# A change to a kernel

A Trainium2 kernel in raw Bass. Each change is traced through the code before it is run; then its result is given, and at the end why.

## The inputs

From the reference program:

~~~python
D_MODEL = 1024
BATCH = 1
SEQ = 256
DEPTH = 2
GRID_W = 64
CTX_LEN = 256
HEAD_DIM = 64
ROPE_BASE = 10000.0
NORM_EPS = 1e-6
GN_EPS = 1e-5
NEG_INF = -1e30
NA_HEADS = D_MODEL // HEAD_DIM // 2
NA_ROWS = 8
NA_COLS = 16
RET_HEADS = D_MODEL // HEAD_DIM // 2
RET_CHUNK = 128
W_A = NA_HEADS * HEAD_DIM
W_B = RET_HEADS * HEAD_DIM
AB_SPLITS = (W_A, 2 * W_A, 3 * W_A, 3 * W_A + W_B, 3 * W_A + 2 * W_B, 3 * W_A + 3 * W_B)
AB_IN = 3 * W_A + 4 * W_B
AB_OUT = W_A + W_B
SWA_Q_HEADS = D_MODEL // HEAD_DIM
SWA_KV_HEADS = 4
SWA_WINDOW = 128
SWA_Q_W = SWA_Q_HEADS * HEAD_DIM
SWA_KV_W = SWA_KV_HEADS * HEAD_DIM
SWA_IN = SWA_Q_W + 2 * SWA_KV_W
SWA_OUT = SWA_Q_W
PEER_HEADS = 8
PEER_KEYS = 128
PEER_EXPERTS = PEER_KEYS * PEER_KEYS
PEER_TOPK = 16
PEER_QDIM = 256
PEER_BLOCK = 128
kernel_name = 'hybrid_na_retention_swa_peer'
_drawn_inputs = setup_inputs
def setup_inputs(seed: int = 0) -> dict:
    key = jax.random.key(seed)
    ks = jax.random.split(key, 24)
    f32 = jnp.float32
    n_even = (DEPTH + 1) // 2
    n_odd = DEPTH // 2
    nrm = lambda k, shape, s: jax.random.normal(k, shape, f32) * s
    base_decay = jnp.log(-jnp.log1p(-jnp.power(2.0, -5.0 - jnp.arange(RET_HEADS, dtype=f32))))
    return {
        'x': nrm(ks[0], (BATCH, SEQ, D_MODEL), 1.0),
        'c': nrm(ks[1], (BATCH, D_MODEL), 1.0),
        'ctx': nrm(ks[2], (BATCH, CTX_LEN, D_MODEL), 1.0),
        'c_ctx': nrm(ks[3], (D_MODEL,), 1.0),
        'mod_w': nrm(ks[4], (DEPTH, D_MODEL, 6 * D_MODEL), D_MODEL ** -0.5),
        'mod_b': nrm(ks[5], (DEPTH, 6 * D_MODEL), 0.02),
        'norm1_g': 1.0 + nrm(ks[6], (DEPTH, D_MODEL), 0.02),
        'norm2_g': 1.0 + nrm(ks[7], (DEPTH, D_MODEL), 0.02),
        'ab_w_in': nrm(ks[8], (n_even, D_MODEL, AB_IN), D_MODEL ** -0.5),
        'ab_w_out': nrm(ks[9], (n_even, AB_OUT, D_MODEL), AB_OUT ** -0.5),
        'na_q_norm': 1.0 + nrm(ks[10], (n_even, HEAD_DIM), 0.02),
        'na_k_norm': 1.0 + nrm(ks[11], (n_even, HEAD_DIM), 0.02),
        'na_rpb': nrm(ks[12], (n_even, NA_HEADS, 2 * NA_ROWS - 1, 2 * NA_COLS - 1), 0.1),
        'ret_log_decay': base_decay[None, None, :] + nrm(ks[13], (n_even, 2, RET_HEADS), 0.05),
        'swa_w_in': nrm(ks[14], (n_odd, D_MODEL, SWA_IN), D_MODEL ** -0.5),
        'swa_w_out': nrm(ks[15], (n_odd, SWA_OUT, D_MODEL), SWA_OUT ** -0.5),
        'swa_q_norm': 1.0 + nrm(ks[16], (n_odd, HEAD_DIM), 0.02),
        'swa_k_norm': 1.0 + nrm(ks[17], (n_odd, HEAD_DIM), 0.02),
        'swa_sink': nrm(ks[18], (n_odd, SWA_Q_HEADS), 0.5),
        'peer_w_q': nrm(ks[19], (DEPTH, D_MODEL, PEER_HEADS * PEER_QDIM), D_MODEL ** -0.5),
        'peer_sub_keys': nrm(ks[20], (DEPTH, PEER_HEADS, 2, PEER_KEYS, PEER_QDIM // 2), (PEER_QDIM // 2) ** -0.5),
        'peer_u': nrm(ks[21], (DEPTH, PEER_EXPERTS, D_MODEL), D_MODEL ** -0.5),
        'peer_v': nrm(ks[22], (DEPTH, PEER_EXPERTS, D_MODEL), 0.5),
    }
def setup_inputs(seed=0):
    import zlib
    import numpy as np
    out = dict(_drawn_inputs(seed))
    spreads = {}
    factors = {'na_q_norm': 5.492,
     'na_k_norm': 4.765,
     'na_rpb': 3.386,
     'swa_q_norm': 8.0,
     'swa_k_norm': 8.0,
     'swa_sink': 8.0}
    for name, (base, spread) in spreads.items():
        noise = np.random.default_rng([zlib.crc32(name.encode()), seed]).standard_normal(out[name].shape)
        drawn = base * np.exp(spread * noise) if base else spread * noise
        out[name] = __import__('jax').numpy.asarray(drawn.astype(out[name].dtype))
    for name, factor in factors.items():
        out[name] = (out[name] * factor).astype(out[name].dtype)
    return out
~~~

## The kernel

This version passes the check below. Parts that the changes do not touch are left out, as marked.

~~~python
from contextlib import ExitStack
import numpy as np
import concourse.bass as bass
from concourse import mybir
ALU = mybir.AluOpType
ACT = mybir.ActivationFunctionType
AX = mybir.AxisListType.X
F32 = mybir.dt.float32
U32 = mybir.dt.uint32
P = 128
D = 1024
KC = D // P
TOK = 256
NT = 2 * TOK // P
HD = 64
GRID_W = 64
NA_ROWS, NA_COLS = 8, 16
WINDOW = 128
NEG = -1e30
LOWEST = -3.4e38
HEADS0 = 8
HEADS1, KV1 = 16, 4
BLK = 512
NW = 3
PH = 8
TOPK = 16
NU = 8
NV = 4
NR = 4
T_ID = 0
T_ROPE = T_ID + P
T_DIST = T_ROPE + 2 * 96
T_MASK = T_DIST + 2 * TOK
T_IOTA = T_MASK + 2 * TOK
T_END = T_IOTA + TOPK
def constant_table():
    t = np.zeros((P, T_END), np.float32)
    t[:, T_ID:T_ID + P] = np.eye(P)
    tok = np.arange(TOK)
    nf = HD // 4
    inv = np.power(10000.0, -np.arange(nf) / nf)
    ang = np.concatenate([(tok // GRID_W)[:, None] * inv, (tok % GRID_W)[:, None] * inv], axis=1)
    rope = np.concatenate([np.cos(ang), -np.sin(ang), np.sin(ang)], axis=1)
    t[:, T_ROPE:T_DIST] = rope.reshape(2, P, 96).transpose(1, 0, 2).reshape(P, 192)
    i, j = np.arange(TOK)[None, :], np.arange(TOK)[:, None]
    t[:, T_DIST:T_MASK] = (i - j).reshape(2, P, TOK).transpose(1, 0, 2).reshape(P, 2 * TOK)
    out = np.abs(i - j) > WINDOW
    t[:, T_MASK:T_IOTA] = np.where(out, NEG, 0.0).reshape(2, P, TOK).transpose(1, 0, 2).reshape(P, 2 * TOK)
    t[:, T_IOTA:] = np.arange(TOPK)
    return t
def bias_places():
    rows = TOK // GRID_W
    kr = min(NA_ROWS, rows)
    t = np.arange(TOK)
    r, c = t // GRID_W, t % GRID_W
    r0 = np.clip(r - kr // 2, 0, rows - kr)
    c0 = np.clip(c - NA_COLS // 2, 0, GRID_W - NA_COLS)
    dr = r[None, :] - r[:, None] + NA_ROWS - 1
    dc = c[None, :] - c[:, None] + NA_COLS - 1
    inside = ((r[None] >= r0[:, None]) & (r[None] < r0[:, None] + kr)
              & (c[None] >= c0[:, None]) & (c[None] < c0[:, None] + NA_COLS))
    return dr, np.where(inside, dc, 2 * NA_COLS - 1)
def spread(costs, first, last):
    total, at, out = sum(costs), 0.0, []
    for c in costs:
        out.append(first + int(at / total * (last - first)))
        at += c
    return out
def backbone(nc, a, out):
    with ExitStack() as ctx:
        def sb(name, shape, dt=F32):
            return ctx.enter_context(nc.sbuf_tensor(name, shape, dt))
        def sem(name):
            return ctx.enter_context(nc.semaphore(name))
        PASS = [(0, [2, 3]), (0, [0, 1]), (1, [0]), (1, [1])]
        NORM = [(0, [2, 3]), (0, [0, 1]), (1, [2, 3]), (1, [0]), (1, [1])]
        KIND0 = ["q", "k", "v", "rq", "rk", "rv", "gate"]
        UNITS, U_OF = [], []
        for l, tl in NORM:
# ... lines 80 to 87 left out
        NORMED, TURNED = ("q", "k", "kv"), ("q", "k", "kv", "rq", "rk")
        normed = [sum(u[3] in NORMED for u in UNITS[:n]) for n in range(len(UNITS) + 1)]
        turned = [sum(u[3] in TURNED for u in UNITS[:n]) for n in range(len(UNITS) + 1)]
        ITEMS, I_OF = [], []
# ... lines 92 to 95 left out
        XN_OF = np.cumsum([0] + [len(tl) for _, tl in NORM]).tolist()
        T_OF = np.cumsum([0] + [len(tl) for _, tl in PASS]).tolist()
        TILE = [(l, t) for l, tl in PASS for t in tl]
        RET = [0, HEADS0, 3 * HEADS0]
        RMS = {k: n for n, k in enumerate([("n1", 0), ("n2", 0), ("n1", 1), ("n2", 1), ("n1", 2), ("n1", 3),
                                           ("n1", 4), ("n2", 2), ("n2", 3)])}
        ROW = {k: n for n, k in enumerate([(p, w) for p in range(4) for w in ("g1", "g2", "A2", "sh2")
                                           if (p, w) != (3, "g2")])}
        VEC = {"g1": 2, "sh2": 3, "A2": 4, "g2": 5}
        X = sb("resid", [P, NT, D])
        W = sb("wring", [P, NW, 2048])
        G2 = sb("g2_rows", [P, 2, D])
        TB = sb("table", [P, T_END])
        VC = sb("vec_cols", [P, P])
        MC = [sb(f"mod_cols{l}", [P, 48, 2]) for l in range(2)]
        SC = sb("silu_c", [P, 2, KC])
        gains = sb("gains", [P, 4, HD])
        LG = sb("log_gamma", [P, 4, 16])
# ... lines 114 to 118 left out
        TOPV = sb("top_vals", [P, 3, 16, TOPK])
        TOPI = sb("top_idx", [P, 3, 16, TOPK], U32)
        spare = sb("spare", [P, 2, P])
        IDX = sb("idx", [P, NR, TOPK], U32)
        BEST = sb("best", [P, NR, TOPK])
        EXPS = sb("exps", [P, NR, TOPK])
        EZ = sb("exp_sum", [P, 3, NR])
        ri = sb("route_idx", [P, 3, TOPK], U32)
        rf = sb("route_idx_f", [P, 4, TOPK])
        rc = sb("route_cand", [P, 2, TOPK * TOPK])
        av_ = sb("act_w", [P, 3, 2, TOPK])
        diag = sb("diag", [P, NV, P])
        TMP = sb("tmp", [P, 512])
        UB = sb("u_rows", [P, NU, D])
        VB = sb("v_rows", [P, NV, D])
        H2 = sb("h2", [P, 3, D])
        AR = sb("arena", [P, 18432])
        PS = ctx.enter_context(nc.psum_tensor("ps", [P, 8, 512], F32))
        ident = TB[:, T_ID:T_ID + P]
        def view(a0, n, pattern, **k):
            return AR[:, a0:a0 + n].rearrange(pattern, **k)
        QA = view(0, 2048, "p (w c n) -> p w c n", w=2, c=4)
        KA = view(2048, 4096, "p (w c n) -> p w c n", w=2, c=4)
        VA = view(6144, 4096, "p (w t n) -> p w t n", w=2, t=NT)
        SK = view(0, 2048, "p (h n) -> p h n", h=16)
# ... lines 144 to 146 left out
        O = view(10240, 2048, "p (t n) -> p t n", t=2)
        XN = O
        HT = view(12288, 2048, "p (k n) -> p k n", k=KC)
        M0 = 14336
        SQ = view(M0, 1024, "p (b n) -> p b n", b=2)
        QN = view(M0 + 1024, 1024, "p (b n) -> p b n", b=2)
        T1, T2 = AR[:, M0 + 2048:M0 + 2560], AR[:, M0 + 2560:M0 + 3072]
        PB = view(M0, 1024, "p (b n) -> p b n", b=2)
        PT = view(M0 + 1024, 1024, "p (b k n) -> p b k n", b=2, k=4)
        NB = view(M0 + 3072, 1024, "p (b t n) -> p b t n", b=2, t=2)
        ST = view(M0, 2048, "p (b w n) -> p b w n", b=2, w=2)
        DC = view(M0 + 2048, 1024, "p (w n) -> p w n", w=2)
        DT = view(M0 + 3072, 1024, "p (w n) -> p w n", w=2)
        OC = view(M0, 1024, "p (t n) -> p t n", t=2)
        G1 = AR[:, M0:M0 + 1024]
        YT = view(M0 + 1024, 1024, "p (b n) -> p b n", b=2)
        ROWS2 = view(M0 + 2048, 2048, "p (w n) -> p w n", w=2)
        MR = AR[0:2, M0 + 2048:M0 + 3072].rearrange("p (b n) -> p b n", b=2)
        QTB = view(M0, 512, "p (b n) -> p b n", b=2)
# ... lines 166 to 182 left out
        pq_mm, pq_ev, ps_mm, tp_done = sem("pq_mm"), sem("pq_ev"), sem("ps_mm"), sem("tp_done")
        routed, exps_done = sem("routed"), sem("exps_done")
        u_in = [sem(f"u_in{i}") for i in range(NU)]
        v_in = [sem(f"v_in{i}") for i in range(NV)]
        u_dot, act_done, w_ready = sem("u_dot"), sem("gelu_done"), sem("w_ready")
        dg_ready, v_used, tile_added, st_out = sem("diag_ready"), sem("v_used"), sem("tile_added"), sem("st_out")
        blocks = []
        def group(kind, l, n, b, split, freed):
            for half in range(2):
                blocks.append(((kind, n, b, half), kind, l, b, split, half, freed[half]))
        for n in range(12):
            group("mod", 0, 0, n, "C", [(mod_mm, 2 * n + 1), (mod_mm, 2 * n + 2)])
        def in_groups(j):
            u0, u1 = U_OF[j]
            for g in dict.fromkeys(UNITS[u][1] for u in range(u0, u1)):
                last = max(u for u in range(u0, u1) if UNITS[u][1] == g)
                group("in", NORM[j][0], j, g, "K", [(pr_half, last + 1), (pr_mm, last + 1)])
        def out_groups(p):
            nt, o0 = len(PASS[p][1]), 2 * T_OF[p]
            for b in range(2):
                group("out", PASS[p][0], p, b, "K", [(op_half, o0 + nt * (b + 1)), (op_mm, o0 + nt * (b + 1))])
            for b in range(4):
                group("wq", PASS[p][0], p, b, "C", [(pq_mm, 16 * p + 4 * b + 2), (pq_mm, 16 * p + 4 * b + 4)])
# ... lines 206 to 216 left out
        def w_wait(eng, key):
            n = place[key]
            eng.wait_ge(w_in[n % NW], 16 * (n // NW + 1))
            return W[:, n % NW, :]
        def c_norm(j):
            return [2.0] + [0.5 * len(NORM[j][1])] * 4
        def c_proj(j):
            u0, u1 = U_OF[j]
            return [7.2] * (u1 - u0) + [0.5] * 2
        def c_attn(p):
            i0, i1 = I_OF[p]
            return [2.9] * (i1 - i0) + [1.0] * 2
        def c_ret(p):
            return [4.0] * (HEADS0 + 1) + [2.0]
        def c_out(p):
            nt = len(PASS[p][1])
            return [1.8] + [0.5] * (2 * nt) + [6.8] * (2 * nt)
        def c_prep(p):
            nt = len(PASS[p][1])
            return [1.8] * 3 + [2.5] + [0.5] * (2 * nt) + [1.95 * nt] * 16 + [0.5]
        def table_of(*parts):
            out = {}
            for costs, first, last in parts:
                for s in spread(costs, first, last):
                    out[s] = out.get(s, 0) + 1
            return out
        S1 = TOPK * 8
        c1 = c_norm(1) + c_proj(1) + c_attn(1) + c_ret(1) + c_out(1) + c_prep(1)
        c3 = c_attn(3) + c_out(3) + c_prep(3)
        WINDOWS = [(0, 4), (4, 6)]
        READY = [3 + 1 + 2 * len(tl) + 5 for _, tl in PASS]
        BESIDE = {0: table_of((c_prep(0)[READY[0]:], 1, 19), (c1, 19, 14 * TOPK + 8),
                              ([3.4] * 24 + [1.0], 2 * S1, 3 * S1), (c_norm(2) + c_proj(2), 3 * S1, 3 * S1 + 24),
                              (c_norm(3) + c_proj(3), 3 * S1 + 26, 4 * S1 - 10)),
                  4: table_of((c_prep(2)[READY[2]:], 4 * S1 + 1, 4 * S1 + 13), (c3, 4 * S1 + 13, 4 * S1 + 6 * TOPK + 8))}
        def chain(*steps):
            for s in steps:
                yield from s
        def ready(p, steps):
            for _ in range(READY[p]):
                next(steps)
            return steps
        def steps_at(T0, slot, steps):
            for _ in range(BESIDE[T0].get(slot, 0)):
                next(steps)
        block = ctx.enter_context(nc.Block())
        @block.sync
        def _(sp):
            sp.dma_start(TB[:, :], a["table"]).then_inc(ld_tab, 16)
            sm = W[:, 2, :]
            sp.dma_start(sm[0:96, 0:P], a["mod_b"].rearrange("l (j p) -> (l j) p", p=P)).then_inc(ld_row, 16)
            sp.dma_start(sm[96:112, 0:P], a["norm1_g"].rearrange("l (j p) -> (l j) p", p=P)).then_inc(ld_row, 16)
            sp.dma_start(sm[112:128, 0:P], a["norm2_g"].rearrange("l (j p) -> (l j) p", p=P)).then_inc(ld_row, 16)
            sp.dma_start(sm[0:8, P:2 * P], a["c"].rearrange("b (j p) -> (b j) p", p=P)).then_inc(ld_row, 16)
            sp.dma_start(sm[8:16, P:2 * P], a["c_ctx"].rearrange("(j p) -> j p", p=P)).then_inc(ld_row, 16)
            src = {"mod": lambda l: a["mod_w"][l], "in": lambda l: (a["ab_w_in"], a["swa_w_in"])[l][0],
                   "out": lambda l: (a["ab_w_out"], a["swa_w_out"])[l][0], "wq": lambda l: a["peer_w_q"][l]}
            for n, (_, kind, l, b, split, half, _) in enumerate(blocks):
                if n == 2:
                    sp.wait_ge(setup_t, 2)
                if n >= NW:
                    sp.wait_ge(*blocks[n - NW][6])
                w = src[kind](l)
                if split == "K":
                    w = w[half * 512:(half + 1) * 512, b * BLK:(b + 1) * BLK]
                else:
                    w = w[:, b * BLK + half * 256:b * BLK + (half + 1) * 256]
                cols = 512 if split == "K" else 256
                sp.dma_start(W[:, n % NW, :].rearrange("p (k n) -> p k n", n=cols),
                             w.rearrange("(k p) n -> p k n", p=P)).then_inc(w_in[n % NW], 16)
            sp.wait_ge(tile_added, len(TILE))
            sp.dma_start(out.rearrange("b (t p) d -> p (b t) d", p=P), X[:, 0:2, :]).then_inc(st_out, 16)
            sp.wait_ge(st_out, 16)
        @block.gpsimd
        def _(pool):
            def gather(table, g, j, ring, nring, landed):
                nc.gpsimd.indirect_dma_start(
                    out=ring[:, j % nring, :], out_offset=None, in_=table,
                    in_offset=bass.IndirectOffsetOnAxis(ap=IDX[:, g % NR, j:j + 1], axis=0))\
                    .then_inc(landed[j % nring], 16)
            for T0, T1_ in WINDOWS:
                l = TILE[T0][0]
                for g in range(8 * T0, 8 * T1_ + 1):
                    if g < 8 * T1_:
                        pool.wait_ge(routed, g + 1)
                    for j in range(TOPK):
                        if g < 8 * T1_:
                            if TOPK * g + j >= NU:
                                pool.wait_ge(u_dot, TOPK * g + j - NU + 1)
                            gather(a[f"peer_u{l}"], g, j, UB, NU, u_in)
                        if g > 8 * T0:
                            if TOPK * (g - 1) + j >= NV:
                                pool.wait_ge(v_used, TOPK * (g - 1) + j - NV + 1)
                            gather(a[f"peer_v{l}"], g - 1, j, VB, NV, v_in)
        @block.tensor
        def _(pe):
            def turn(dst, src, n=P):
                return nc.tensor.transpose(dst, src, ident[0:n, 0:n])
            def ada(l):
                for b in range(12):
                    for half in range(2):
                        w = w_wait(pe, ("mod", l, b, half)).rearrange("p (k n) -> p k n", n=256)
                        for k in range(KC):
                            mm = nc.tensor.matmul(PS[0:2, b % 2, half * 256:(half + 1) * 256], SC[:, :, k], w[:, k, :],
                                                  start=k == 0, stop=k == KC - 1)
                        mm.then_inc(mod_mm, 1)
                        if half == 0 and b >= 1:
                            mod_turn(l, b - 1)
                        yield
                mod_turn(l, 11)
                yield
            def mod_turn(l, b):
                if l == 1 and b == 0:
                    pe.wait_ge(row_ev, ROW[1, "sh2"] + 1)
                pe.wait_ge(mod_row, 12 * l + b + 1)
                for jj in range(4):
                    j = 4 * b + jj
                    mm = turn(PS[:, 5, 2 * j:2 * j + 2], MR[:, b % 2, jj * P:(jj + 1) * P], 2)
                mm.then_inc(mod_tr, 1)
            def row(p, which):
                l, tl = PASS[p]
                c, v, n = tl[0] // 2, VEC[which], ROW[p, which]
                pe.wait_ge(mc_done, l + 1)
                if n:
                    pe.wait_ge(row_ev, n)
                for k in range(KC):
                    mm = nc.tensor.matmul(PS[:, 4 + k // 4, (k % 4) * P:(k % 4 + 1) * P],
                                          MC[l][:, v * KC + k, c:c + 1].broadcast_to([P, P]), ident, start=True, stop=True)
                mm.then_inc(row_mm, 1)
            def norm1(j):
                yield
                tl = NORM[j][1]
                nt = len(tl)
                pe.wait_ge(n1_xn, XN_OF[j + 1])
                pe.wait_ge(*[(mc_done, 1), (tp_done, 16), (tp_done, 32), (pr_ev, turned[U_OF[2][1]]),
                             (pr_ev, turned[U_OF[3][1]])][j])
                for m in range(4):
                    u = 4 * j + m
                    if m >= 2:
                        pe.wait_ge(n1_ev, u - 1)
                    for kk in range(2):
                        for e in range(nt):
                            mm = turn(PS[:, 2 + m % 2, (kk * nt + e) * P:(kk * nt + e + 1) * P],
# ... lines 360 to 362 left out
            def proj(j):
# ... lines 364 to 368 left out
                for u in range(u0, u1 + 2):
# ... lines 370 to 379 left out
                    m = u - 2
                    if m >= u0 and UNITS[m][3] in TURNED:
                        n = turned[m]
                        pe.wait_ge(pr_qn, n + 1)
# ... lines 384 to 491 left out
                    for half in range(2):
                        w = w_wait(pe, ("out", p, b, half)).rearrange("p (k n) -> p k n", n=512)
                        for k in range(4):
                            mm = nc.tensor.matmul(PS[:, u % 2, :], HT[:, 4 * half + k, (t % 2) * P:(t % 2 + 1) * P], w[:, k, :],
                                                  start=half + k == 0, stop=half + k == 4)
                        mm.then_inc((op_half, op_mm)[half], 1)
                    yield
            def prep(p):
                l, tl = PASS[p]
                nt, t0 = len(tl), T_OF[p]
                for which in ("g2", "A2", "sh2"):
                    if (p, which) in ROW:
                        row(p, which)
                    yield
                yield
                pe.wait_ge(op_x, 2 * (t0 + nt))
                for n in range(2 * nt):
                    t, q = t0 + n // 2, n % 2
                    pe.wait_ge(n2_h, t + 1)
                    if n >= 2:
                        pe.wait_ge(n2_ev, 2 * t0 + n - 1)
                    for c in range(4):
                        mm = turn(PS[:, 2 + n % 2, c * P:(c + 1) * P], H2[:, t % 3, (4 * q + c) * P:(4 * q + c + 1) * P])
                    mm.then_inc(n2_tr, 1)
                    yield
                pe.wait_ge(n2_ev, 2 * (t0 + nt))
                pe.wait_ge(sk_in, 16 * min(p + 1, 3))
                lo = (tl[0] % 2) * P
                for hp in range(17):
                    if hp < 16:
                        n = 16 * p + hp
                        w = w_wait(pe, ("wq", p, hp // 4, hp % 4 // 2)).rearrange("p (k n) -> p k n", n=256)
                        if hp >= 2:
                            pe.wait_ge(pq_ev, n - 1)
                        for k in range(KC):
                            mm = nc.tensor.matmul(PS[:, hp % 2, 0:nt * P], w[:, k, (hp % 2) * P:(hp % 2 + 1) * P],
                                                  HT[:, k, lo:lo + nt * P], start=k == 0, stop=k == KC - 1)
                        mm.then_inc(pq_mm, 1)
                    if hp >= 1:
                        m = hp - 1
                        pe.wait_ge(pq_ev, 16 * p + m + 1)
                        if m >= 2:
                            pe.wait_ge(tp_done, 16 * p + m - 1)
                        for e in range(nt):
                            mm = nc.tensor.matmul(PS[:, 2 + m % 2, e * P:(e + 1) * P], QTB[:, m % 2, e * P:(e + 1) * P],
                                                  SK[:, m, :], start=True, stop=True)
                        mm.then_inc(ps_mm, 1)
                    yield
            def gathers(T0, T1_, steps):
                for slot in range(S1 * T0, S1 * T1_ + TOPK):
                    steps_at(T0, slot, steps)
                    s = slot - TOPK
                    if s < S1 * T0:
                        continue
                    if s % S1 == 0 and s:
                        pe.wait_ge(tile_added, s // S1)
                    j = s % TOPK
                    pe.wait_ge(v_in[j % NV], 16 * (s // NV + 1))
                    pe.wait_ge(dg_ready, s + 1)
                    for e in range(2):
                        mm = nc.tensor.matmul(PS[:, 6 + e, :], diag[:, j % NV, :], VB[:, j % NV, e * 512:(e + 1) * 512],
                                              start=s % S1 == 0, stop=s % S1 == S1 - 1, skip_group_check=True)
                    mm.then_inc(v_used, 1)
                assert next(steps, "end") == "end"
            pe.wait_ge(ld_tab, 16)
            pe.wait_ge(ld_row, 80)
            turn(PS[:, 6, 0:P], W[:, 2, 0:P]).then_inc(setup_t, 1)
            turn(PS[:, 7, 0:16], W[0:16, 2, P:2 * P], 16).then_inc(setup_t, 1)
            pe.wait_ge(setup_sc, 1)
            for _ in chain(ada(0), norm1(0), proj(0), attn(0), ret(0), outp(0)):
                pass
            rest = ready(0, prep(0))
            gathers(0, 4, chain(rest, norm1(1), proj(1), attn(1), ret(1), outp(1), prep(1),
                                ada(1), norm1(2), proj(2), norm1(3), proj(3)))
            for _ in chain(norm1(4), proj(4), attn(2), outp(2)):
                pass
            rest = ready(2, prep(2))
            gathers(4, 6, chain(rest, attn(3), outp(3), prep(3)))
        @block.scalar
        def _(act):
            def load_bias(h):
                act.dma_start(NB[:, h % 2, :, :], a["nab"][h].rearrange("(t p) n -> p t n", p=P)).then_inc(nb_in[h % 2], 16)
            def root(which, n, tl):
                act.wait_ge(n_ms, RMS[which, n] + 1)
                lo, hi = tl[0], tl[-1] + 1
                nc.scalar.activation(st[:, 2, lo:hi], st[:, 1, lo:hi], ACT.Sqrt).then_inc(n_rt, 1)
            def ada(l):
                for n in range(25):
                    b = n // 2
                    if n % 2:
                        act.wait_ge(mod_mm, 24 * l + n + 1)
                        if b >= 2:
                            act.wait_ge(mod_tr, 12 * l + b - 1)
                        nc.scalar.activation(MR[:, b % 2, :], PS[0:2, b % 2, :], ACT.Copy).then_inc(mod_row, 1)
                    yield
            def norm1(j):
                l, tl = NORM[j]
                root("n1", j, tl)
                act.wait_ge(n_rs, RMS["n1", j] + 1)
                for t in tl:
                    nc.scalar.activation(XN[:, t % 2, :], X[:, t, :], ACT.Copy, scale=st[:, 3, t:t + 1]).then_inc(n1_xn, 1)
                yield
                for m in range(4):
                    yield
            def proj(j):
                u0, u1 = U_OF[j]
                for u in range(u0, u1 + 2):
                    if u < u1 and UNITS[u][3] in NORMED:
                        n = normed[u]
                        wd = 256 if UNITS[u][3] == "kv" else 512
                        act.wait_ge(pr_mm, u + 1)
                        if n >= 2:
                            act.wait_ge(pr_ms, n - 1)
                        if UNITS[u][0] == 1 and turned[u] >= 2:
                            act.wait_ge(pr_qn, turned[u] - 1)
                        nc.scalar.activation(SQ[:, n % 2, 0:wd], PS[:, (0, 1, 4)[u % 3], 0:wd], ACT.Square).then_inc(pr_sq, 1)
                    m = u - 1
                    if u0 <= m < u1 and UNITS[m][3] in NORMED:
                        n = normed[m]
                        act.wait_ge(pr_ms, n + 1)
                        nc.scalar.activation(nst[:, n % 2, 1, :], nst[:, n % 2, 0, :], ACT.Sqrt).then_inc(pr_rt, 1)
                    m = u - 2
                    if m >= u0 and UNITS[m][3] in TURNED:
                        l, g, t, kind = UNITS[m]
                        n = turned[m]
# ... lines 617 to 626 left out
            def attn(p):
# ... lines 628 to 638 left out
                for i in range(i0, i1 + 2):
                    if i < i1:
# ... lines 641 to 643 left out
                        if i - 2 >= i0:
                            act.wait_ge(at_tr, i - 1)
                        if p == 1 and t == 0 and 1 <= h < HEADS0 - 1:
                            load_bias(h + 1)
                        if l == 1:
# ... lines 649 to 667 left out
                            nc.scalar.activation(DT[:, 1, :], dist, ACT.Exp, scale=LG[:, 1, 8 + h:9 + h],
                                                 bias=LG[:, 2, 8 + h:9 + h]).then_inc(rt_exp, 1)
                    yield
                act.wait_ge(rt_var, p + 1)
                nc.scalar.activation(gst[:, 2, :, :], gst[:, 1, :, :], ACT.Sqrt).then_inc(rt_sd, 1)
                yield
            def outp(p):
                l, tl = PASS[p]
                nt, t0 = len(tl), T_OF[p]
                yield
                for n in range(2 * nt):
                    t, q = tl[n // 2], n % 2
                    act.wait_ge(op_tr, 2 * t0 + n + 1)
                    if n == 0 and p < 3:
                        act.dma_start(SK, a["subk"][l]).then_inc(sk_in, 16)
                    nc.scalar.activation(HT[:, 4 * q:4 * q + 4, (t % 2) * P:(t % 2 + 1) * P],
                                         PS[:, 2 + n % 2, :].rearrange("p (c n) -> p c n", c=4), ACT.Copy).then_inc(op_ev, 1)
                    yield
                for u in range(2 * nt):
                    yield
            def prep(p):
                l, tl = PASS[p]
                nt, t0 = len(tl), T_OF[p]
                for _ in range(3):
                    yield
                root("n2", p, tl)
                yield
                for n in range(2 * nt):
                    t, q = tl[n // 2], n % 2
                    act.wait_ge(n2_tr, 2 * t0 + n + 1)
                    nc.scalar.activation(HT[:, 4 * q:4 * q + 4, (t % 2) * P:(t % 2 + 1) * P],
                                         PS[:, 2 + n % 2, :].rearrange("p (c n) -> p c n", c=4), ACT.Copy).then_inc(n2_ev, 1)
                    yield
                for hp in range(17):
                    if hp < 16:
                        act.wait_ge(pq_mm, 16 * p + hp + 1)
                        if hp >= 2:
                            act.wait_ge(ps_mm, 16 * p + hp - 1)
                        nc.scalar.activation(QTB[:, hp % 2, 0:nt * P], PS[:, hp % 2, 0:nt * P], ACT.Copy).then_inc(pq_ev, 1)
                    yield
            def exps(g):
                act.wait_ge(routed, g + 1)
                if g >= NR:
                    act.wait_ge(w_ready, g - NR + 1)
                nc.scalar.activation(EXPS[:, g % NR, :], BEST[:, g % NR, :], ACT.Exp, bias=EZ[:, 0, g % NR:g % NR + 1],
                                     accum_out=EZ[:, 1, g % NR:g % NR + 1]).then_inc(exps_done, 1)
            def gathers(T0, T1_, steps):
                exps(8 * T0)
                exps(8 * T0 + 1)
                for slot in range(S1 * T0, S1 * T1_ + TOPK):
                    s = slot - TOPK
                    g, j = divmod(s, TOPK)
                    if s >= S1 * T0 and j == 0:
                        act.wait_ge(u_dot, s + TOPK)
                        nc.scalar.activation(av_[:, 1, g % 2, :], av_[:, 0, g % 2, :], ACT.Gelu).then_inc(act_done, 1)
                    steps_at(T0, slot, steps)
                    if s < S1 * T0:
                        continue
                    if j == 0:
                        act.wait_ge(w_ready, g + 1)
                    if s >= NV:
                        act.wait_ge(v_used, s - NV + 1)
                    nc.scalar.activation(diag[:, j % NV, :], ident, ACT.Copy, scale=av_[:, 2, g % 2, j:j + 1]).then_inc(dg_ready, 1)
                    if j == TOPK - 1 and g + 2 < 8 * T1_:
                        exps(g + 2)
                assert next(steps, "end") == "end"
            act.dma_start(X[:, 0:2, :], a["x"].rearrange("b (t p) d -> p (b t) d", p=P)).then_inc(ld_x, 16)
            act.dma_start(X[:, 2:4, :], a["ctx"].rearrange("b (t p) d -> p (b t) d", p=P)).then_inc(ld_x, 16)
            for n, name in enumerate(["na_q_norm", "na_k_norm", "swa_q_norm", "swa_k_norm"]):
                act.dma_start(gains[:, n, :], a[name].broadcast_to([P, HD])).then_inc(ld_g, 16)
            act.dma_start(LG[:, 3, :], a["ret_log_decay"].rearrange("a b c -> a (b c)").broadcast_to([P, 16])).then_inc(ld_g, 16)
            act.dma_start(sink[:, 0, :], a["swa_sink"].broadcast_to([P, HEADS1])).then_inc(ld_g, 16)
            act.wait_ge(setup_t, 2)
            nc.scalar.activation(SC[:, :, :], PS[:, 7, 0:16].rearrange("p (c k) -> p c k", c=2), ACT.Silu).then_inc(setup_sc, 1)
            act.wait_ge(ld_g, 96)
            nc.scalar.activation(LG[:, 0, :], LG[:, 3, :], ACT.Exp).then_inc(lg_e, 1)
            act.wait_ge(ld_x, 32)
            for _ in chain(ada(0), norm1(0), proj(0), attn(0), ret(0), outp(0)):
                pass
            rest = ready(0, prep(0))
            gathers(0, 4, chain(rest, norm1(1), proj(1), attn(1), ret(1), outp(1), prep(1),
                                ada(1), norm1(2), proj(2), norm1(3), proj(3)))
            for _ in chain(norm1(4), proj(4), attn(2), outp(2)):
                pass
            rest = ready(2, prep(2))
            gathers(4, 6, chain(rest, attn(3), outp(3), prep(3)))
        @block.vector
        def _(v):
            count = [0]
            def link(ins):
                count[0] += 1
                ins.then_inc(dv, 1)
                v.wait_ge(dv, count[0])
            def rms(which, n, tl, junk):
                for t in tl:
                    ins = nc.vector.tensor_tensor_reduce(junk(t), X[:, t, :], X[:, t, :], 1.0, 0.0, ALU.mult, ALU.add,
                                                         st[:, 0, t:t + 1])
                link(ins)
                lo, hi = tl[0], tl[-1] + 1
                nc.vector.tensor_scalar(st[:, 1, lo:hi], st[:, 0, lo:hi], 1.0 / D, 1e-6, ALU.mult, ALU.add).then_inc(n_ms, 1)
                v.wait_ge(n_rt, RMS[which, n] + 1)
                nc.vector.reciprocal(st[:, 3, lo:hi], st[:, 2, lo:hi]).then_inc(n_rs, 1)
                v.wait_ge(n_rs, RMS[which, n] + 1)
            def row(dst, p, which):
                n = ROW[p, which]
                v.wait_ge(row_mm, n + 1)
                nc.vector.tensor_copy(dst, PS[:, 4:6, :].rearrange("p b n -> p (b n)")).then_inc(row_ev, 1)
            def mod_cols(l):
                v.wait_ge(mod_tr, 12 * (l + 1))
                link(nc.vector.tensor_tensor(MC[l][:, :, :], PS[:, 5, 0:96].rearrange("p (j c) -> p j c", c=2),
                                             VC[:, 48 * l:48 * l + 48].unsqueeze(2).broadcast_to([P, 48, 2]), ALU.add))
                for at, gn in ((8, 96 + 8 * l), (32, 112 + 8 * l)):
                    ins = nc.vector.scalar_tensor_tensor(
                        out=MC[l][:, at:at + 8, :], in0=MC[l][:, at:at + 8, :], scalar=1.0,
                        in1=VC[:, gn:gn + 8].unsqueeze(2).broadcast_to([P, 8, 2]), op0=ALU.add, op1=ALU.mult)
                ins.then_inc(mc_done, 1)
            def ada(l):
                for _ in range(24):
                    yield
                mod_cols(l)
                yield
# ... lines 789 to 805 left out
            def part_a(u):
                n = normed[u]
                nh = 4 if UNITS[u][3] == "kv" else 8
                v.wait_ge(pr_sq, n + 1)
                if nh < 8:
                    nc.vector.memset(nst[:, n % 2, 2, nh:8], 1.0)
                link(nc.vector.tensor_reduce(nst[:, n % 2, 2, 0:nh], SQ[:, n % 2, 0:nh * HD].rearrange("p (h d) -> p h d", d=HD),
                                             AX, ALU.add))
                nc.vector.tensor_scalar(nst[:, n % 2, 0, :], nst[:, n % 2, 2, :], 1.0 / HD, 1e-6, ALU.mult, ALU.add)\
                  .then_inc(pr_ms, 1)
            def free_psum(u, ins):
                ins.then_inc(pr_free, 1)
                v.wait_ge(pr_free, u + 1)
            def heads(x):
                return x.rearrange("p (h d) -> p h d", d=HD)
            def rotated(src, nh, t):
                r0 = T_ROPE + 96 * t
                cos = TB[:, r0:r0 + 32].unsqueeze(1).unsqueeze(1).broadcast_to([P, nh, 2, 32])
                nsin = TB[:, r0 + 32:r0 + 64].unsqueeze(1).broadcast_to([P, nh, 32])
                sin = TB[:, r0 + 64:r0 + 96].unsqueeze(1).broadcast_to([P, nh, 32])
                s4 = src.rearrange("p (h e d) -> p h e d", e=2, d=32)
                t1 = T1[:, 0:nh * HD].rearrange("p (h e d) -> p h e d", e=2, d=32)
                t2 = T2[:, 0:nh * HD].rearrange("p (h e d) -> p h e d", e=2, d=32)
                nc.vector.tensor_tensor(t1, s4, cos, ALU.mult)
                nc.vector.tensor_tensor(t2[:, :, 0, :], s4[:, :, 1, :], nsin, ALU.mult)
                return nc.vector.tensor_tensor(t2[:, :, 1, :], s4[:, :, 0, :], sin, ALU.mult)
# ... lines 832 to 884 left out
            def proj(j):
                u0, u1 = U_OF[j]
                for u in range(u0, u1 + 2):
                    if u < u1 and UNITS[u][3] in NORMED:
                        part_a(u)
                    if u0 <= u - 1 < u1:
                        part_b(u - 1)
                    yield
# ... lines 893 to 923 left out
            def decay_arg(p, h):
                dist = TB[:, T_DIST:T_DIST + 2 * TOK]
                n = HEADS0 * p + h
                if n >= 1:
                    v.wait_ge(rt_exp, n)
                nc.vector.tensor_scalar(DT[:, 0, :], dist, 0.0, LG[:, 0, h:h + 1], ALU.max, ALU.mult)
                link(nc.vector.tensor_scalar(DT[:, 1, :], dist, 0.0, LG[:, 1, 8 + h:9 + h], ALU.min, ALU.mult))
                nc.vector.tensor_tensor(DT[:, 0, :], DT[:, 0, :], DT[:, 1, :], ALU.add).then_inc(rt_arg, 1)
# ... lines 932 to 988 left out
            def prep(p):
# ... lines 990 to 1001 left out
                if t0 + nt > 3:
                    v.wait_ge(u_dot, S1 * (t0 + nt - 3))
                rms("n2", p, tl, lambda t: H2[:, (t0 + tl.index(t)) % 3, :])
                for e, t in enumerate(tl):
# ... lines 1006 to 1034 left out
            def route(g):
                T, h = divmod(g, 8)
                vals, idx = TOPV[:, T % 3, 2 * h:2 * h + 2, :], TOPI[:, T % 3, 2 * h:2 * h + 2, :]
                best = BEST[:, g % NR, :]
                if g >= 1:
                    v.wait_ge(routed, g)
                if g >= NR:
                    v.wait_ge(exps_done, g - NR + 1)
                    v.wait_ge(v_used, TOPK * (g - NR + 1))
                nc.vector.tensor_copy(rf[:, 0:2, :], idx)
                cand = rc[:, 0, :].rearrange("p (i j) -> p i j", j=TOPK)
                link(nc.vector.tensor_tensor(cand, vals[:, 0, :].unsqueeze(2).broadcast_to([P, TOPK, TOPK]),
                                             vals[:, 1, :].unsqueeze(1).broadcast_to([P, TOPK, TOPK]), ALU.add))
                link(nc.vector.max(best[:, 0:8], rc[:, 0, :]))
                nc.vector.tensor_scalar(EZ[:, 0, g % NR:g % NR + 1], best[:, 0:1], -1.0, None, ALU.mult)
                nc.vector.max_index(ri[:, 0, 0:8], best[:, 0:8], rc[:, 0, :])
                link(nc.vector.match_replace(rc[:, 1, :], best[:, 0:8], rc[:, 0, :], LOWEST))
                link(nc.vector.max(best[:, 8:16], rc[:, 1, :]))
                link(nc.vector.max_index(ri[:, 0, 8:16], best[:, 8:16], rc[:, 1, :]))
                nc.vector.tensor_single_scalar(ri[:, 1, :], ri[:, 0, :], 4, ALU.logical_shift_right)
                link(nc.vector.tensor_single_scalar(ri[:, 2, :], ri[:, 0, :], TOPK - 1, ALU.bitwise_and))
                link(nc.vector.tensor_copy(rf[:, 2:4, :], ri[:, 1:3, :]))
                for p in range(2):
                    oh = rc[:, p, :].rearrange("p (s k) -> p s k", k=TOPK)
                    ins = nc.vector.tensor_tensor(oh, rf[:, 2 + p, :].unsqueeze(2).broadcast_to([P, TOPK, TOPK]),
                                                  TB[:, T_IOTA:T_END].unsqueeze(1).broadcast_to([P, TOPK, TOPK]), ALU.is_equal)
                link(ins)
                for p in range(2):
                    oh = rc[:, p, :].rearrange("p (s k) -> p s k", k=TOPK)
                    ins = nc.vector.tensor_tensor(oh, oh, rf[:, p, :].unsqueeze(1).broadcast_to([P, TOPK, TOPK]), ALU.mult)
                link(ins)
                link(nc.vector.tensor_reduce(rf[:, 2:4, :], rc[:, :, :].rearrange("p b (s k) -> p b s k", k=TOPK), AX, ALU.add))
                nc.vector.scalar_tensor_tensor(out=IDX[:, g % NR, :], in0=rf[:, 2, :], scalar=float(P), in1=rf[:, 3, :],
                                               op0=ALU.mult, op1=ALU.add).then_inc(routed, 1)
            def weigh(g):
                v.wait_ge(exps_done, g + 1)
                link(nc.vector.reciprocal(EZ[:, 2, g % NR:g % NR + 1], EZ[:, 1, g % NR:g % NR + 1]))
                v.wait_ge(act_done, g + 1)
                if g >= 2:
                    v.wait_ge(dg_ready, TOPK * (g - 1))
                nc.vector.scalar_tensor_tensor(out=av_[:, 2, g % 2, :], in0=av_[:, 1, g % 2, :], scalar=EZ[:, 2, g % NR:g % NR + 1],
                                               in1=EXPS[:, g % NR, :], op0=ALU.mult, op1=ALU.mult).then_inc(w_ready, 1)
            def add_tile(T):
                t = TILE[T][1]
                v.wait_ge(v_used, S1 * (T + 1))
                for e in range(2):
                    cols = slice(e * 512, (e + 1) * 512)
                    link(nc.vector.tensor_tensor(TMP[:, :], PS[:, 6 + e, :], G2[:, (0, 0, 1, 1, 0, 0)[T], cols], ALU.mult))
                    ins = nc.vector.tensor_tensor(X[:, t, cols], X[:, t, cols], TMP[:, :], ALU.add)
                    if e == 0:
                        link(ins)
                ins.then_inc(tile_added, 1)
                v.wait_ge(tile_added, T + 1)
            def gathers(T0, T1_, steps):
                route(8 * T0)
                route(8 * T0 + 1)
                for slot in range(S1 * T0, S1 * T1_ + TOPK):
                    steps_at(T0, slot, steps)
                    if slot >= S1 * T1_:
                        continue
                    g, j = divmod(slot, TOPK)
                    v.wait_ge(u_in[j % NU], 16 * (slot // NU + 1))
                    if j == 0 and g >= 2:
                        v.wait_ge(act_done, g - 1)
                    nc.vector.tensor_tensor_reduce(UB[:, j % NU, :], UB[:, j % NU, :], H2[:, g // 8 % 3, :], 1.0, 0.0,
                                                   ALU.mult, ALU.add, av_[:, 0, g % 2, j:j + 1]).then_inc(u_dot, 1)
                    if j == TOPK - 1:
                        weigh(g)
                        if g % 8 == 0 and g > 8 * T0:
                            add_tile(g // 8 - 1)
                        if g + 2 < 8 * T1_:
                            route(g + 2)
                assert next(steps, "end") == "end"
                add_tile(T1_ - 1)
            v.wait_ge(setup_t, 1)
            link(nc.vector.tensor_copy(VC[:, :], PS[:, 6, 0:P]))
            v.wait_ge(lg_e, 1)
            link(nc.vector.tensor_scalar(LG[:, 1, :], LG[:, 0, :], 1.0, None, ALU.mult))
            link(nc.vector.tensor_scalar(LG[:, 2, :], LG[:, 0, :], -float(TOK), None, ALU.mult))
            link(nc.vector.tensor_scalar(LG[:, 0, :], LG[:, 0, :], -1.0, None, ALU.mult))
            nc.vector.tensor_scalar(sink[:, 1, :], sink[:, 0, :], -1.0, None, ALU.mult).then_inc(lg_done, 1)
            v.wait_ge(ld_x, 32)
            v.wait_ge(ld_g, 96)
            n0 = norm1(0)
            next(n0)
            mod_cols(0)
            for _ in chain(n0, proj(0), attn(0), ret(0), outp(0)):
                pass
            rest = ready(0, prep(0))
            gathers(0, 4, chain(rest, norm1(1), proj(1), attn(1), ret(1), outp(1), prep(1),
                                ada(1), norm1(2), proj(2), norm1(3), proj(3)))
            for _ in chain(norm1(4), proj(4), attn(2), outp(2)):
                pass
            rest = ready(2, prep(2))
            gathers(4, 6, chain(rest, attn(3), outp(3), prep(3)))
_INS = ["x", "c", "ctx", "c_ctx", "mod_w", "mod_b", "norm1_g", "norm2_g", "ab_w_in", "ab_w_out", "na_q_norm",
        "na_k_norm", "ret_log_decay", "swa_w_in", "swa_w_out", "swa_q_norm", "swa_k_norm", "swa_sink",
        "peer_w_q"]
def kernel(**inputs):
    import concourse.bacc as _bacc
    from concourse.bass_utils import run_bass_kernel_spmd as _run
    nc = _bacc.Bacc("TRN2", target_bir_lowering=False, num_devices=1)
    laid = {name: np.asarray(inputs[name]) for name in _INS}
    laid["table"] = constant_table()
    rpb = np.asarray(inputs["na_rpb"])[0]
    dr, dc = bias_places()
    padded = np.concatenate([rpb, np.full(rpb.shape[:2] + (1,), NEG, rpb.dtype)], axis=2)
    laid["nab"] = padded[:, dr, dc]
    sk = np.asarray(inputs["peer_sub_keys"])
    laid["subk"] = np.ascontiguousarray(sk.transpose(0, 4, 1, 2, 3)).reshape(2, P, 16, P)
    for l in range(2):
        laid[f"peer_u{l}"] = np.asarray(inputs["peer_u"])[l]
        laid[f"peer_v{l}"] = np.asarray(inputs["peer_v"])[l]
    arrays, aps = {}, {}
    for name, arr in laid.items():
        arr = np.ascontiguousarray(arr)
        arrays[f"in_{name}"] = arr
        aps[name] = nc.dram_tensor(f"in_{name}", arr.shape, mybir.dt.from_np(arr.dtype), kind="ExternalInput").ap()
    out = nc.dram_tensor("out_0", (1, TOK, D), F32, kind="ExternalOutput").ap()
# ... lines 1154 to 1157 left out
~~~

## The check

Each version is built for the chip and then run in the instruction-level simulator with its race detector on. The run must end, and the outputs must be finite and agree with the reference within bounds. A version can fail by a data race, a semaphore race, a deadlock, NaN or inf, wrong values, a read of memory that it has not written, or a refusal by the build. The simulator fills memory that was never written with NaN and refuses most reads of bytes that still belong to an earlier tile.

## Change 1, to the kernel above

~~~diff
--- before.py
+++ after.py
@@ -27,6 +27,7 @@
 NU = 8
 NV = 4
 NR = 4
+LAG = TOPK + 4
 T_ID = 0
 T_ROPE = T_ID + P
 T_DIST = T_ROPE + 2 * 96
@@ -296,18 +297,18 @@
                     .then_inc(landed[j % nring], 16)
             for T0, T1_ in WINDOWS:
                 l = TILE[T0][0]
-                for g in range(8 * T0, 8 * T1_ + 1):
-                    if g < 8 * T1_:
-                        pool.wait_ge(routed, g + 1)
-                    for j in range(TOPK):
-                        if g < 8 * T1_:
-                            if TOPK * g + j >= NU:
-                                pool.wait_ge(u_dot, TOPK * g + j - NU + 1)
-                            gather(a[f"peer_u{l}"], g, j, UB, NU, u_in)
-                        if g > 8 * T0:
-                            if TOPK * (g - 1) + j >= NV:
-                                pool.wait_ge(v_used, TOPK * (g - 1) + j - NV + 1)
-                            gather(a[f"peer_v{l}"], g - 1, j, VB, NV, v_in)
+                for slot in range(S1 * T0, S1 * T1_ + LAG):
+                    if slot < S1 * T1_:
+                        if slot % TOPK == 0:
+                            pool.wait_ge(routed, slot // TOPK + 1)
+                        if slot >= NU:
+                            pool.wait_ge(u_dot, slot - NU + 1)
+                        gather(a[f"peer_u{l}"], slot // TOPK, slot % TOPK, UB, NU, u_in)
+                    s = slot - LAG
+                    if s >= S1 * T0:
+                        if s >= NV:
+                            pool.wait_ge(v_used, s - NV + 1)
+                        gather(a[f"peer_v{l}"], s // TOPK, s % TOPK, VB, NV, v_in)
         @block.tensor
         def _(pe):
             def turn(dst, src, n=P):
@@ -538,9 +539,9 @@
                         mm.then_inc(ps_mm, 1)
                     yield
             def gathers(T0, T1_, steps):
-                for slot in range(S1 * T0, S1 * T1_ + TOPK):
+                for slot in range(S1 * T0, S1 * T1_ + LAG):
                     steps_at(T0, slot, steps)
-                    s = slot - TOPK
+                    s = slot - LAG
                     if s < S1 * T0:
                         continue
                     if s % S1 == 0 and s:
@@ -714,12 +715,13 @@
             def gathers(T0, T1_, steps):
                 exps(8 * T0)
                 exps(8 * T0 + 1)
-                for slot in range(S1 * T0, S1 * T1_ + TOPK):
-                    s = slot - TOPK
+                for slot in range(S1 * T0, S1 * T1_ + LAG):
+                    s = slot - LAG
+                    if slot % TOPK == 0 and S1 * T0 < slot <= S1 * T1_:
+                        g = slot // TOPK - 1
+                        act.wait_ge(u_dot, slot)
+                        nc.scalar.activation(av_[:, 1, g % 2, :], av_[:, 0, g % 2, :], ACT.Gelu).then_inc(act_done, 1)
                     g, j = divmod(s, TOPK)
-                    if s >= S1 * T0 and j == 0:
-                        act.wait_ge(u_dot, s + TOPK)
-                        nc.scalar.activation(av_[:, 1, g % 2, :], av_[:, 0, g % 2, :], ACT.Gelu).then_inc(act_done, 1)
                     steps_at(T0, slot, steps)
                     if s < S1 * T0:
                         continue
@@ -1088,8 +1090,12 @@
             def gathers(T0, T1_, steps):
                 route(8 * T0)
                 route(8 * T0 + 1)
-                for slot in range(S1 * T0, S1 * T1_ + TOPK):
+                for slot in range(S1 * T0, S1 * T1_ + LAG):
                     steps_at(T0, slot, steps)
+                    if slot % TOPK == 1 and S1 * T0 + TOPK < slot <= S1 * T1_ + 1:
+                        weigh(slot // TOPK - 1)
+                    if slot % S1 == LAG and slot - S1 >= S1 * T0 and slot < S1 * T1_:
+                        add_tile(slot // S1 - 1)
                     if slot >= S1 * T1_:
                         continue
                     g, j = divmod(slot, TOPK)
@@ -1099,9 +1105,6 @@
                     nc.vector.tensor_tensor_reduce(UB[:, j % NU, :], UB[:, j % NU, :], H2[:, g // 8 % 3, :], 1.0, 0.0,
                                                    ALU.mult, ALU.add, av_[:, 0, g % 2, j:j + 1]).then_inc(u_dot, 1)
                     if j == TOPK - 1:
-                        weigh(g)
-                        if g % 8 == 0 and g > 8 * T0:
-                            add_tile(g // 8 - 1)
                         if g + 2 < 8 * T1_:
                             route(g + 2)
                 assert next(steps, "end") == "end"
~~~

### Trace

1. The hunks in order.
 - Constant `LAG = TOPK + 4` = 20.
 - Pool: one slot loop; u gather at `slot`, v gather at `s = slot - LAG`; UB, VB, IDX; waits `routed`, `u_dot`, `v_used`.
 - PE `gathers`: range end and `s` use LAG; diag, VB, PS banks 6 and 7.
 - Scalar `gathers`: Gelu moves to `slot % TOPK == 0`, ahead of the diag of `s`; `av_[:, 0/1]`, `act_done`.
 - Vector `gathers`: `weigh` moves to `slot % TOPK == 1`, `add_tile` to `slot % S1 == LAG`.
 - Vector: the old `weigh`/`add_tile` at `j == TOPK - 1` go; `route(g + 2)` stays there.

2. Pool order in window (0,4): S1 = 128, slots 0..531. Slot 0 waits `routed >= 1`; slots 8 and up wait `u_dot >= slot - 7`. At slot 20, s = 0, v gather of group 0. At slot 24, s = 4 waits `v_used >= 1`. Last: slot 531, s = 511. Window (4,6): slots 512..787, s from 512 to 767. Slot 512 waits `u_dot >= 505`, long met; s = 512 waits `v_used >= 509`. Counts agree with the ring sizes.

3. IDX lifetime. v gather of group g reads `IDX[:, g % NR]` through slot 16g+15+20 = 16g+35. `route(g+4)` overwrites it after `v.wait_ge(v_used, TOPK * (g - NR + 1))`, that is, all 16(g+1) v rows through group g used. `route(G)` is called at slot 16(G-2)+15 = 16G-17; with G = g+4 that is slot 16g+47. v row 16g+15 is at slot 16g+35, before 47. Does the wait depend on a later vector instruction? PE use of s = 16g+15 needs diag, which needs weigh(g) at vector slot 16g+17, already issued. Pool must reach slot 16g+35, needing `u_dot >= 16g+28`, done by slot 16g+27. It closes.

4. Gelu on the scalar queue. At slot 16 in window 0, g = 0, `u_dot >= 16`: 16 dots of group 0. For slot = 512, `slot <= S1 * T1_`, g = 31 handled. In window 4, slot 512 is not > 512; slot 528 gives g = 32. So every g gets one Gelu, in order, and `act_done` counts g+1. The variable `g` is then recomputed by `divmod(s, TOPK)` for the rest.

5. Gelu writes `av_[:, 1, g % 2]`; weigh(g-2) reads the same buffer. What orders them? Gelu g waits `u_dot >= 16g+16`; vector issues weigh(g-2) at slot 16(g-1)+1, well ahead of dot 16g+15 on the in-order queue. The scalar queue waited `w_ready >= g'+1` at the diag with j = 0: s = 16(g-2) at slot 16g-12, before Gelu g at slot 16g+16. That wait carries g-1 = weigh(g-2) completed. Closed by `act.wait_ge(w_ready, g + 1)`. For the first window, g = 2: slot 48 versus diag slot 20.

6. Dots write `av_[:, 0, g % 2, j]`; Gelu(g-2) reads that. The vector line `if j == 0 and g >= 2: v.wait_ge(act_done, g - 1)` covers it: at slot 32, needs act_done 1, from the scalar at slot 16. The beside-steps of scalar sit between; steps of slot order are the same on each engine, and the Gelu stands before `steps_at` in the scalar loop, so a Gelu at slot 16 precedes steps of slot 16. No cycle there.

7. weigh's conditions. weigh(g) at vector slot 16(g+1)+1, g = slot//16 - 1. Range `S1*T0+TOPK < slot <= S1*T1_+1`: slot 17 gives g = 0; slot 513 gives g = 31, and it stands before `if slot >= S1 * T1_: continue`. For window (4,6), first is slot 529, g = 32; slot 513 is excluded, since 513 > 528 is false. All once.

8. weigh(g) waits `dg_ready >= 16(g-1)`, meaning diags through group g-2. Its diag s = 16(g-2)+15 = 16g-17 is at scalar slot 16g+3. weigh at slot 16g+17. Does that scalar slot need anything of the vector later than slot 16g+17? It needs `v_used >= s-3`, PE slot 16g-1 or so, and Pool's v gathers, needing u_dot up to 16g-4. Fine. Diag s = 16g at slot 16g+20 waits `w_ready >= g+1`, vector slot 16g+17. Earlier in slot order. Good.

9. weigh(g) waits `act_done >= g+1` from scalar slot 16g+16, which waits `u_dot >= 16g+16`, vector slot 16g+15. Then scalar's steps at slot 16g+16 come after the Gelu; vector's steps at slots 16g+16 and 16g+17 come before weigh. Those steps could wait on scalar steps of the same slot, which follow the Gelu, whose dependency is already issued. Good.

10. exps. `exps(g+2)` at scalar after diag s with j = 15, slot 16g+35, waiting `routed >= g+3` (vector route(g+2) at slot 16g+15) and `w_ready >= g-1`. weigh(g+2) at vector slot 16g+49 waits it. But `route(G)` waits `exps_done >= G-3`: route(g+5) at vector slot 16g+63 wants exps(g+1). Emitted at 16g+19. Earlier. Good. EXPS and EZ: exps(g) overwrites `EXPS[g%4]` after `w_ready >= g-3`. `EZ[:, 0]` write by route(G) follows `exps_done`. But route(G) also writes BEST only; exps of G-4 is counted. Closed.

11. add_tile. `slot % 128 == 20`, slot - 128 >= 128*T0, slot < 128*T1_. Window 0: 148, 276, 404 give T = 0, 1, 2; the final `add_tile(T1_ - 1)` gives 3. Window 4: slot 660 gives `660//128 - 1` = 4, then 5 at the end. At slot 148 the vector waits `v_used >= 128`, that is s = 127 at PE slot 147. Pool slot 147 needs `u_dot >= 140`; done. PE's next tile, s = 128 at slot 148: steps of slot 148 on PE run first, then `pe.wait_ge(tile_added, 1)`. Vector's slot 148 steps also come before add_tile. Both engines order steps, then tile; the scalar runs its slot 148 steps, then diag 128, which needs weigh(8) at vector slot 145. `act.wait_ge(v_used, 125)` is met before. No cycle.

12. Who else waits on add_tile or the dots? `prep` waits `u_dot >= S1*(t0+nt-3)` and reads X; and `G2` in add_tile uses `(0,0,1,1,0,0)[T]`, with G2 rows rewritten by later preps. add_tile(0) moved from slot 143 to slot 148 and add_tile(2) from 399 to 404. norm1 steps of pass 2 read X tiles 2 and 3, with BESIDE placing `c_norm(2)` from slot 384, the first step there. norm1(2) covers `(1, [2, 3])`, i.e. tiles 2 and 3; PASS order gives TILE 0, 1 = tokens 2, 3, added at slots 148 and 276, before 384. norm1(3), tile X[0], TILE 2, begins at `3 * S1 + 26` = 410; add_tile(2) is at 404. Earlier by six slots, on the same vector queue; closed by `v.wait_ge(tile_added, T + 1)` ahead of rms.

13. Does the scalar's norm1(3) read of X[0] hold? It goes through `n_rs` from the vector's rms, after that tile_added wait. For norm1(4), X[1], it runs after the window and the final add_tile(3). In window 4, the side work is the rest of prep(2), then attn(3), outp(3), prep(3): outp(3) adds to X[1], different from TILE 4's X[0]. Closed.

14. G2 overwrites: prep(1) writes row 1 within 19..232 while add_tile(0) reads row 0. prep(2)'s row 0 write comes in the READY part or before, after window 0. Printed lines order these on one engine.

15. H2 `g // 8 % 3`: the dots keep their slots; prep's `u_dot` wait is untouched. Window end: the BESIDE last slots, 502 and 760ish, are below the new ends 532 and 788, so `assert next(steps, "end")` holds.

16. Tightest resource: VB ring and diag with NV = 4 keep `v_used >= s - 3`. New DVE neighbours: weigh's last instruction before a dot writing `av_[:, 0, g % 2, 1]`, a different plane from planes 1 and 2. Previously Gelu(g) was ordered before dots of group g+2; unchanged. The next route reads none of weigh's outputs.

17. Weighing: every count is met, slot order gives no cycle, and each buffer has a completed wait. The riskiest access is Gelu's overwrite of `av_[:, 1]`, closed by the `w_ready` wait of step 5; next is norm1(3) after add_tile(2), closed by `tile_added`. Left-out norm1, prep and attn lines add some doubt. Forecast: it passes.

Verdict before the run: it passes the check (chance of passing: 85 in 100).

### Result

The version passed the check.

## Why change 1 passed

A near version deadlocked:

~~~text
DeadlockException: Deadlock detected!
simulate(): machine quiescent with 8 timeline(s) still parked — deadlock:
  Core 0: ACT waits for DVE, DVE waits for ACT.
  Core 0: ACT is stuck at I-14901 (Activation, kernel.py:578): n_ms (Sem118) is 6 and must be >= 7. DVE I-19496 (TensorScalarPtr, kernel.py:769) would add 1, but comes 9 instructions after I-19480, where DVE is stuck; 2 more instructions would add to it.
  Core 0: DVE is stuck at I-19480 (Reciprocal, kernel.py:1073): exps_done (Sem166) is 32 and must be >= 33. ACT I-15018 (Activation, kernel.py:713) would add 1, but comes 79 instructions after I-14901, where ACT is stuck; 15 more instructions would add to it.
[cut]
~~~

From that version to this one:

~~~diff
--- before.py
+++ after.py
@@ -1093,5 +1093,5 @@
                 for slot in range(S1 * T0, S1 * T1_ + LAG):
                     steps_at(T0, slot, steps)
-                    if slot % TOPK == 1 and slot > S1 * T0 + TOPK:
+                    if slot % TOPK == 1 and S1 * T0 + TOPK < slot <= S1 * T1_ + 1:
                         weigh(slot // TOPK - 1)
                     if slot % S1 == LAG and slot - S1 >= S1 * T0 and slot < S1 * T1_:
~~~

The place most easily broken is `weigh` at its new position. `LAG` runs each vector window 20 slots past its last dot, and the call stands before `if slot >= S1 * T1_:`, so that `continue` does not stop it. With `slot % TOPK == 1`, the first window's tail (slots 512 to 531) holds two candidates: 513, which is group 31 and due, and 529, which is group 32 and belongs to the next window.

The bound `slot <= S1 * T1_ + 1` admits 513 and refuses 529. The near version lacked it. There slot 529 called `weigh(32)`, whose first line waits `exps_done >= 33`. The message shows DVE on that Reciprocal with `exps_done` at 32.

The 33rd exp, `exps(32)`, is issued at the start of `gathers(4, 6, ...)`. ACT reaches it only after `norm1(4)`, whose `root` waits `n_ms >= 7` (`RMS["n1", 4]` is 6). DVE would supply that after leaving the first window, so each waits for the other.

The rule comes from the code and the message: an engine must not wait, inside one window, for an increment the other engine issues only after work that first needs an instruction of this engine that comes after that wait. With the bound, slots 17 to 513 weigh groups 0 to 31, and slots 529 to 769 weigh groups 32 to 47, once each.

On a chip. No chip run of this version is shown, and a pass in the simulator leaves that open.

The trace in hindsight. The forecast was right. Step 7 decided it: it applied the bound and found 513 last, but never tried slot 529 in the first window, so the deadlock the bound prevents went unnamed, and step 17 ranked Gelu's overwrite highest.

False: step 15, "760ish": the second table ends below `4 * S1 + 6 * TOPK + 8` = 616. Step 10, "also writes BEST only": `route` also writes IDX, rf, rc, ri and EZ. Step 8, "u_dot up to 16g-4": the v row that diag waits on is 16g-21, gathered at Pool slot 16g-1, which needs 16g-8.

Step 14's G2 writes and parts of steps 12 and 13 rested on left-out lines; the pass settles them for the simulated run only.

To carry over. When a software pipeline's lag grows past one group, list every slot of each window's tail that meets a periodic condition, and check that none serves a group whose producer is issued only in the next window.
